# Placement of the scalar engine's store of the PLE product within the prologue, with semaphore declarations reflowed

A Trainium2 kernel in raw Bass, reviewed for correctness before it was run.

## The reference

~~~python
import math
import jax, jax.numpy as jnp
from jax import lax
import numpy as np
D_MODEL = 2048
BATCH = 1
SEQ = 512
DEPTH = 1
N_HEADS_A = 8
HEAD_DIM_A = 128
D_A = N_HEADS_A * HEAD_DIM_A
MOBA_BLOCK = 256
MOBA_TOPK = 3
Q_CHUNK = 32
N_BUCKETS = 32
MAX_DISTANCE = 128
N_HEADS_B = 8
QK_DIM_B = 128
V_DIM_B = 128
D_B_QK = N_HEADS_B * QK_DIM_B
D_B = N_HEADS_B * V_DIM_B
RET_CHUNK = 128
ROT_BASE = 10000.0
D_PLE = 256
EPS = 1e-6
SPLIT_SIZES = (D_A, D_A, D_A, D_A, D_B_QK, D_B_QK, D_B, D_B, D_MODEL, D_MODEL)
D_IN = sum(SPLIT_SIZES)
kernel_name = 'hybrid_moba_retention_gated_block'
def rms_norm(x, g):
    xf = x.astype(jnp.float32)
    y = xf * lax.rsqrt(jnp.mean(xf * xf, axis=-1, keepdims=True) + EPS)
    return (y * g.astype(jnp.float32)).astype(x.dtype)
def t5_bucket(n):
    max_exact = N_BUCKETS // 2
    nf = jnp.maximum(n, 1).astype(jnp.float32)
    large = max_exact + (jnp.log(nf / max_exact) / math.log(MAX_DISTANCE / max_exact)
                         * (N_BUCKETS - max_exact)).astype(jnp.int32)
    large = jnp.minimum(large, N_BUCKETS - 1)
    return jnp.where(n < max_exact, n, large)
def moba_attention(q, k, v, rel_bias):
    B, S, H, dh = q.shape
    f32 = jnp.float32
    L = MOBA_BLOCK
    nb = -(-S // L)
    s_pad = nb * L
    pad = ((0, 0), (0, s_pad - S), (0, 0), (0, 0))
    qh = jnp.pad(q.astype(f32), pad).transpose(0, 2, 1, 3)
    kb = jnp.pad(k.astype(f32), pad).transpose(0, 2, 1, 3).reshape(B, H, nb, L, dh)
    vb = jnp.pad(v.astype(f32), pad).transpose(0, 2, 1, 3).reshape(B, H, nb, L, dh)
    k_mean = jnp.mean(kb, axis=3)
    gate = jnp.einsum('bhsd,bhnd->bhsn', qh, k_mean)
    q_blk = jnp.arange(s_pad) // L
    past = jnp.arange(nb)[None, :] < q_blk[:, None]
    gate = jnp.where(past[None, None], gate, -jnp.inf)
    n_sel = max(1, min(MOBA_TOPK, nb - 1))
    top_val, top_idx = lax.top_k(gate, n_sel)
    sel_valid = jnp.isfinite(top_val)
    scale = dh ** -0.5
    rel_bias_t = rel_bias.astype(f32).T
    bi = jnp.arange(B)[:, None, None, None]
    hi = jnp.arange(H)[None, :, None, None]
    hi5 = jnp.arange(H)[None, :, None, None, None]
    ar_q = jnp.arange(Q_CHUNK)
    ar_l = jnp.arange(L)
    def chunk(c):
        q0 = c * Q_CHUNK
        qc = lax.dynamic_slice_in_dim(qh, q0, Q_CHUNK, axis=2)
        idx = lax.dynamic_slice_in_dim(top_idx, q0, Q_CHUNK, axis=2)
        valid = lax.dynamic_slice_in_dim(sel_valid, q0, Q_CHUNK, axis=2)
        qpos = q0 + ar_q
        k_sel = kb[bi, hi, idx]
        v_sel = vb[bi, hi, idx]
        s_sel = jnp.einsum('bhqd,bhqnld->bhqnl', qc, k_sel) * scale
        kpos_sel = idx[..., None] * L + ar_l
        dist_sel = qpos[None, None, :, None, None] - kpos_sel
        s_sel = s_sel + rel_bias_t[hi5, t5_bucket(jnp.maximum(dist_sel, 0))]
        s_sel = jnp.where(valid[..., None], s_sel, -jnp.inf)
        blk = q0 // L
        k_own = lax.dynamic_index_in_dim(kb, blk, axis=2, keepdims=False)
        v_own = lax.dynamic_index_in_dim(vb, blk, axis=2, keepdims=False)
        s_own = jnp.einsum('bhqd,bhld->bhql', qc, k_own) * scale
        dist_own = qpos[:, None] - (blk * L + ar_l)[None, :]
        s_own = s_own + rel_bias_t[:, t5_bucket(jnp.maximum(dist_own, 0))][None]
        s_own = jnp.where((dist_own >= 0)[None, None], s_own, -jnp.inf)
        logits = jnp.concatenate([s_sel.reshape(B, H, Q_CHUNK, n_sel * L), s_own], axis=-1)
        probs = jax.nn.softmax(logits, axis=-1)
        p_sel = probs[..., :n_sel * L].reshape(B, H, Q_CHUNK, n_sel, L)
        p_own = probs[..., n_sel * L:]
        return (jnp.einsum('bhqnl,bhqnld->bhqd', p_sel, v_sel)
                + jnp.einsum('bhql,bhld->bhqd', p_own, v_own))
    out = lax.map(chunk, jnp.arange(s_pad // Q_CHUNK))
    out = out.transpose(1, 0, 3, 2, 4).reshape(B, s_pad, H, dh)
    return out[:, :S]
def rotate_pairs(t, cos, sin):
    t2 = t.reshape(t.shape[:-1] + (t.shape[-1] // 2, 2))
    a, b = t2[..., 0], t2[..., 1]
    return jnp.stack([a * cos - b * sin, b * cos + a * sin], axis=-1).reshape(t.shape)
def retention(q, k, v):
    B, S, H, dk = q.shape
    dv = v.shape[-1]
    f32 = jnp.float32
    C = RET_CHUNK
    N = S // C
    pos = jnp.arange(S, dtype=f32)
    theta = 1.0 / (ROT_BASE ** jnp.linspace(0.0, 1.0, dk // 2, dtype=f32))
    ang = pos[:, None] * theta[None, :]
    cos, sin = jnp.cos(ang)[:, None, :], jnp.sin(ang)[:, None, :]
    q = rotate_pairs(q.astype(f32), cos, sin)
    k = rotate_pairs(k.astype(f32), cos, sin) * (dk ** -0.5)
    log_gamma = jnp.log(1.0 - 2.0 ** (-5.0 - jnp.arange(H, dtype=f32)))
    qc = q.reshape(B, N, C, H, dk).transpose(0, 3, 1, 2, 4)
    kc = k.reshape(B, N, C, H, dk).transpose(0, 3, 1, 2, 4)
    vc = v.astype(f32).reshape(B, N, C, H, dv).transpose(0, 3, 1, 2, 4)
    i = jnp.arange(C)
    diff = i[:, None] - i[None, :]
    decay_mask = jnp.where(diff >= 0,
                           jnp.exp(jnp.maximum(diff, 0).astype(f32) * log_gamma[:, None, None]),
                           0.0)
    inner = jnp.einsum('bhncd,bhnmd->bhncm', qc, kc) * decay_mask[None, :, None]
    o_inner = jnp.einsum('bhncm,bhnme->bhnce', inner, vc)
    zeta = jnp.exp((C - 1 - i).astype(f32)[None, :] * log_gamma[:, None])
    kv = jnp.einsum('bhncd,bhnce->bhnde', kc * zeta[None, :, None, :, None], vc)
    chunk_decay = jnp.exp(C * log_gamma)[None, :, None, None]
    def step(R, kv_n):
        return R * chunk_decay + kv_n, R
    _, R_prev = lax.scan(step, jnp.zeros((B, H, dk, dv), f32), kv.transpose(2, 0, 1, 3, 4))
    xi = jnp.exp((i + 1).astype(f32)[None, :] * log_gamma[:, None])
    o_cross = jnp.einsum('bhncd,nbhde->bhnce', qc * xi[None, :, None, :, None], R_prev)
    o = (o_inner + o_cross).reshape(B, H, S, dv)
    o = o * lax.rsqrt(jnp.mean(o * o, axis=-1, keepdims=True) + EPS)
    return o.transpose(0, 2, 1, 3)
def setup_inputs(seed: int = 0) -> dict:
    key = jax.random.key(seed)
    ks = jax.random.split(key, 13)
    f32 = jnp.float32
    nrm = lambda k, shape, s: jax.random.normal(k, shape, f32) * s
    return {
        'x': nrm(ks[0], (BATCH, SEQ, D_MODEL), 1.0),
        'p': nrm(ks[1], (DEPTH, BATCH, SEQ, D_PLE), 1.0),
        'g_mix': 1.0 + nrm(ks[2], (DEPTH, D_MODEL), 0.02),
        'w_in': nrm(ks[3], (DEPTH, D_MODEL, D_IN), D_MODEL ** -0.5),
        'w_a': nrm(ks[4], (DEPTH, D_A, D_MODEL), D_A ** -0.5),
        'w_b': nrm(ks[5], (DEPTH, D_B, D_MODEL), D_B ** -0.5),
        'w_out': nrm(ks[6], (DEPTH, D_MODEL, D_MODEL), D_MODEL ** -0.5),
        'g_ple': 1.0 + nrm(ks[7], (DEPTH, D_MODEL), 0.02),
        'w_ple_gate': nrm(ks[8], (DEPTH, D_MODEL, D_MODEL), D_MODEL ** -0.5),
        'w_ple_proj': nrm(ks[9], (DEPTH, D_PLE, D_MODEL), D_PLE ** -0.5),
        'rel_bias': nrm(ks[10], (N_BUCKETS, N_HEADS_A), 0.5),
        'g_final': 1.0 + nrm(ks[11], (D_MODEL,), 0.02),
    }
def reference(x, p, g_mix, w_in, w_a, w_b, w_out, g_ple, w_ple_gate, w_ple_proj, rel_bias, g_final):
    B, S, _ = x.shape
    split_at = [int(s) for s in np.cumsum(SPLIT_SIZES)[:-1]]
    for i in range(DEPTH):
        h = rms_norm(x, g_mix[i])
        proj = h @ w_in[i]
        q_a, k_a, v_a, z_a, q_b, k_b, v_b, z_b, g_a, g_b = jnp.split(proj, split_at, axis=-1)
        y_a = moba_attention(q_a.reshape(B, S, N_HEADS_A, HEAD_DIM_A),
                             k_a.reshape(B, S, N_HEADS_A, HEAD_DIM_A),
                             v_a.reshape(B, S, N_HEADS_A, HEAD_DIM_A), rel_bias)
        y_a = y_a.reshape(B, S, D_A).astype(x.dtype) * jax.nn.silu(z_a)
        y_b = retention(q_b.reshape(B, S, N_HEADS_B, QK_DIM_B),
                        k_b.reshape(B, S, N_HEADS_B, QK_DIM_B),
                        v_b.reshape(B, S, N_HEADS_B, V_DIM_B))
        y_b = y_b.reshape(B, S, D_B).astype(x.dtype) * jax.nn.silu(z_b)
        merged = jax.nn.sigmoid(g_a) * (y_a @ w_a[i]) + jax.nn.sigmoid(g_b) * (y_b @ w_b[i])
        x = x + merged @ w_out[i]
        hp = rms_norm(x, g_ple[i])
        x = x + jax.nn.sigmoid(hp @ w_ple_gate[i]) * (p[i] @ w_ple_proj[i])
    return rms_norm(x, g_final)
_drawn_inputs = setup_inputs
def setup_inputs(seed=0):
    import zlib
    import numpy as np
    out = dict(_drawn_inputs(seed))
    spreads = {}
    factors = {'g_mix': 4.705, 'g_ple': 8.0, 'rel_bias': 3.112, 'g_final': 2.905}
    for name, (base, spread) in spreads.items():
        noise = np.random.default_rng([zlib.crc32(name.encode()), seed]).standard_normal(out[name].shape)
        drawn = base * np.exp(spread * noise) if base else spread * noise
        out[name] = __import__('jax').numpy.asarray(drawn.astype(out[name].dtype))
    for name, factor in factors.items():
        out[name] = (out[name] * factor).astype(out[name].dtype)
    return out
~~~

## The kernel before

This version passed the check below.

Parts that the change does not touch are left out, as marked.

~~~python
from contextlib import ExitStack
import numpy as np
import concourse.bass as bass
from concourse import mybir
P = 128
S, D = 512, 2048
NH, DH = 8, 128
D_A = NH * DH
D_PLE = 256
EPS = 1e-6
BUCKETS, MAX_DISTANCE = 32, 128
BLOCK = 256
ROT_BASE = 10000.0
CH = 512
KT = D // P
KY = D_A // P
TT = S // P
NC_ = D // CH
RAW = 8
SPLIT = 4
LEAD = SPLIT - 1
GATES = 4 * D_A * 2
REV = 640
MASK = -1.0e30
BIG = 1.0e38
KP = D_PLE // P
HEAD0 = NC_ * KP
MERGE0 = HEAD0 + 2 * NH * KT
MERGE_STEPS = 2 * (KT + KY)
# ... lines 30 to 32 left out
STEPS = LAST0 + 2 * KT
F32, F32R = mybir.dt.float32, mybir.dt.float32r
ACT = mybir.ActivationFunctionType
ALU = mybir.AluOpType
AX = mybir.AxisListType
COPY = ACT.Copy
# ... lines 39 to 59 left out
def hybrid_block(nc, x, p, g_mix, w_in, w_a, w_b, w_out, g_ple, w_ple_gate, w_ple_proj, rel_bias,
# ... lines 61 to 70 left out
    bias_row = nc.dram_tensor("bias_row", [NH, REV], F32)
    bias_rep = nc.dram_tensor("bias_rep", [NH * P * REV + REV], F32)
    ple_kept = nc.dram_tensor("ple_kept", [S, D], F32)
# ... lines 74 to 84 left out
    yT_lo, _ = place("yT_lo", [P, KT, S], F32R)
    raw, _ = place("raw", [P, RAW, CH])
    w_hi, _ = place("w_hi", [P, SPLIT, CH], F32R)
    w_lo, _ = place("w_lo", [P, SPLIT, CH], F32R)
    pT_hi, _ = place("pT_hi", [P, 2, S], F32R)
    pT_lo, _ = place("pT_lo", [P, 2, S], F32R)
# ... lines 91 to 116 left out
    KIB = 1024
    assert region + 52 * KIB <= nc.sbuf_usable_end
    x_nat = at("x_nat", [P, TT, D], F32, region)
    p_nat = at("p_nat", [P, TT, D_PLE], F32, yT_at)
    onehot = at("onehot", [BUCKETS, REV], F32, yT_at + 4 * KIB)
    mask_row = at("mask_row", [NH, REV], F32, yT_at + 7 * KIB)
    bias_vec = at("bias_vec", [NH, REV], F32, yT_at + 10 * KIB)
    rel_sb = at("rel_sb", [BUCKETS, NH], F32, yT_at + 13 * KIB)
    q_sb = at("q_sb", [P, S], F32, region)
    k_sb = at("k_sb", [P, S], F32, region + 2 * KIB)
    v_sb = at("v_sb", [P, S], F32, region + 4 * KIB)
    z_half = at("z_half", [P, S], F32, region + 6 * KIB)
    z_tanh = at("z_tanh", [P, S], F32, region + 8 * KIB)
    probs = at("probs", [P, 10 * P], F32, region + 10 * KIB)
    v_last = at("v_last", [P, DH], F32, region + 15 * KIB)
    pT_last = at("pT_last", [P, P], F32, region + 15 * KIB + 512)
    probsT_hi = at("probsT_hi", [P, TT, S], F32R, region + 16 * KIB)
    probsT_lo = at("probsT_lo", [P, TT, S], F32R, region + 24 * KIB)
    q_hi = at("q_hi", [P, S], F32R, region + 32 * KIB)
    q_lo = at("q_lo", [P, S], F32R, region + 34 * KIB)
    k_hi = at("k_hi", [P, S], F32R, region + 36 * KIB)
    k_lo = at("k_lo", [P, S], F32R, region + 38 * KIB)
    v_hi = at("v_hi", [P, TT, DH], F32R, region + 40 * KIB)
    v_lo = at("v_lo", [P, TT, DH], F32R, region + 42 * KIB)
    table = at("table", [P, S], F32, region + 44 * KIB)
    y32 = at("y32", [P, S], F32, region + 46 * KIB)
    cos_sb = at("cos_sb", [P, S], F32, region + 48 * KIB)
    sin_sb = at("sin_sb", [P, S], F32, region + 50 * KIB)
    rot_cos = at("rot_cos", [P, S], F32, region + 16 * KIB)
    rot_sin = at("rot_sin", [P, S], F32, region + 18 * KIB)
    o_rms = at("o_rms", [P, S], F32, region + 20 * KIB)
    probs_hi = at("probs_hi", [P, 10 * P], F32R, region + 22 * KIB)
    probs_lo = at("probs_lo", [P, 10 * P], F32R, region + 27 * KIB)
    o_sq = at("o_sq", [P, S], F32, region + 38 * KIB)
    osq_hi = at("osq_hi", [P, S], F32R, region + 32 * KIB)
    osq_lo = at("osq_lo", [P, S], F32R, region + 34 * KIB)
    sq_junk = at("sq_junk", [P, D], F32, yT_at + 16 * KIB)
    ple_out = at("ple_out", [P, TT, D], F32, yT_at + 32 * KIB)
    merged = at("merged", [P, KT, S], F32, region)
    g_tanh = at("g_tanh", [P, 4, S], F32, region + 32 * KIB)
    x_res = at("x_res", [P, TT, D], F32, region)
    junk = at("junk", [P, CH], F32, region + 32 * KIB)
    pg_tanh = at("pg_tanh", [P, TT, CH], F32, region + 32 * KIB)
    ple = at("ple", [P, TT, D], F32, hT_at)
    gfin = at("gfin", [P, D], F32, hT_at + 32 * KIB)
    junk2 = at("junk2", [P, CH], F32, hT_at + 40 * KIB)
    with ExitStack() as ctx:
        bank = [ctx.enter_context(nc.psum_tensor(f"bank{i}", [P, CH], F32)) for i in range(8)]
        def sem(name):
            return ctx.enter_context(nc.semaphore(name))
        ident_landed, p_landed, x_landed = sem("ident_landed"), [sem(f"p_landed{c}") for c in range(KP)], [sem(f"x_landed{t}") for t in range(TT)]
        small_landed, rel_landed = sem("small_landed"), sem("rel_landed")
        sq_done, rms_done, inv_done, scaled = sem("sq_done"), sem("rms_done"), sem("inv_done"), sem("scaled")
        ones_set = sem("ones_set")
        bias_mm, bias_added, bias_stored, bias_spread = sem("bias_mm"), sem("bias_added"), sem("bias_stored"), sem("bias_spread")
        p_turned, p_hi, p_lo = sem("p_turned"), sem("p_hi"), sem("p_lo")
        x_turned, h_hi, h_lo = sem("x_turned"), sem("h_hi"), sem("h_lo")
        raw_landed = [sem(f"raw_landed{i}") for i in range(RAW)]
        hi_ready, lo_ready, step_done = sem("hi_ready"), sem("lo_ready"), sem("step_done")
        acc_done = sem("acc_done")
        bank_read = [sem(f"bank_read{j}") for j in range(4)]
        merge_read = [sem(f"merge_read{j}") for j in range(4)]
        v_turned, v_hi_ready, v_lo_ready = sem("v_turned"), sem("v_hi_ready"), sem("v_lo_ready")
        qk_hi, qk_lo = sem("qk_hi"), sem("qk_lo")
        w_hi_ready, w_lo_ready = sem("w_hi_ready"), sem("w_lo_ready")
        k_summed, k_mean_ready = sem("k_summed"), sem("k_mean_ready")
        scores_done, gate_finite, cap_ready = sem("scores_done"), sem("gate_finite"), sem("cap_ready")
        biased, max_ready, exp_done = sem("biased"), sem("max_ready"), sem("exp_done")
        inv_ready, probs_ready = sem("inv_ready"), sem("probs_ready")
        p_turn, pT_hi_ready, pT_lo_ready = sem("p_turn"), sem("pT_hi_ready"), sem("pT_lo_ready")
        zs_ready, table_landed, rot_landed = sem("zs_ready"), sem("table_landed"), sem("rot_landed")
        rot_cos_done, rot_sin_done, rotated = sem("rot_cos_done"), sem("rot_sin_done"), sem("rotated")
        pv_done, osq_ready, mean_done, root_ready = sem("pv_done"), sem("osq_ready"), sem("mean_done"), sem("root_ready")
        osq_split = sem("osq_split")
        oinv_ready, gated, y_ready, y_hi, y_lo = sem("oinv_ready"), sem("gated"), sem("y_ready"), sem("y_hi"), sem("y_lo")
        merged_ready, tanh_ready = sem("merged_ready"), sem("tanh_ready")
        m_hi, m_lo = sem("m_hi"), sem("m_lo")
        xres_landed, x1_sq = sem("xres_landed"), sem("x1_sq")
        ple_stored, ple_landed = sem("ple_stored"), sem("ple_landed")
        x1_turned, hp_hi, hp_lo = sem("x1_turned"), sem("hp_hi"), sem("hp_lo")
        sum1_ready, rms1_ready, inv1_ready, half1_ready = sem("sum1_ready"), sem("rms1_ready"), sem("inv1_ready"), sem("half1_ready")
        gfin_landed, pg_added, x2_ready, x2_sq = sem("gfin_landed"), sem("pg_added"), sem("x2_ready"), sem("x2_sq")
        x2_scaled = sem("x2_scaled")
        sum2_ready, rms2_ready, inv2_ready = sem("sum2_ready"), sem("rms2_ready"), sem("inv2_ready")
        out_ready, last_ready, out_stored = sem("out_ready"), sem("last_ready"), sem("out_stored")
        block = ctx.enter_context(nc.Block())
        def wait_sums(eng, j, group, last_step):
            if j < 3:
                eng.wait_ge(acc_done, group * 3 + (j + 1))
            else:
                eng.wait_ge(step_done, last_step + 1)
        def wait_last_sums(eng, t):
            if t % 2 == 0:
                eng.wait_ge(acc_done, 3 * (G_GATE + NC_ - 1) + t // 2 + 1)
            else:
                eng.wait_ge(step_done, LAST0 + (t // 2 + 1) * KT)
        G_HEAD = NC_
        G_MERGE = G_HEAD + 2 * NH
        G_OUT = G_MERGE + 4 * NC_
        G_GATE = G_OUT + NC_
        R_HEAD = NC_
        R_MERGE = R_HEAD + 2 * NH
        R_OUT = R_MERGE + 2 * NC_
        R_GATE = R_OUT + NC_
        def score_at(t):
            return P * (t * (t + 1) // 2)
        def decayed_at(t):
            return P * (t * TT - t * (t - 1) // 2)
        @block.sync
        def _(sp):
            sp.dma_start(ident[:, :], c_ident).then_inc(ident_landed, 16)
            def vectors():
                with nc.allow_non_contiguous_dma(reason="two [2048] vectors, once"):
                    sp.dma_start(gmix_col[:, :], g_mix.rearrange("l (c p) -> p (l c)", p=P)).then_inc(small_landed, 16)
                    sp.dma_start(gple_col[:, :], g_ple.rearrange("l (c p) -> p (l c)", p=P)).then_inc(small_landed, 16)
                sp.dma_start(rel_sb[:, :], rel_bias).then_inc(rel_landed, 16)
                sp.dma_start(onehot[:, :], c_onehot).then_inc(rel_landed, 16)
                sp.dma_start(mask_row[:, :], c_mask).then_inc(rel_landed, 16)
            def load(step_mod, step, src, waits=True, pairs=False):
                slot = step_mod % RAW
                if waits:
                    sp.wait_ge(lo_ready, step - (RAW - 1))
                dst = raw[:, slot, :].rearrange("p (t c) -> p t c", c=src.shape[-1])
                if pairs:
                    src = src.rearrange("(c two) t n -> two c (t n)", two=2)
                    dst = raw[:, slot, :]
                sp.dma_start(dst, src).then_inc(raw_landed[slot], 16)
            def head_weights(k, family, h):
                cols = W_in[k * P:(k + 1) * P, family * 4 * D_A:(family + 1) * 4 * D_A]
                return cols.rearrange("p (t c) -> p t c", t=4)[:, :, bass.ds(h * DH, DH)]
            def weights(W, k, n):
                return W[k * P:(k + 1) * P, bass.ds(n * CH, CH)].rearrange("p (t c) -> p t c", t=1)
            for n in range(NC_):
                for k in range(KP):
                    if n == 0:
                        sp.dma_start(p_nat[:, :, k * P:(k + 1) * P],
                                     p2d[:, k * P:(k + 1) * P].rearrange("(t p) d -> p t d", p=P)).then_inc(p_landed[k], 16)
                    load(KP * n + k, KP * n + k, weights(W_pp, k, n), waits=False)
            for t in range(TT):
                sp.dma_start(x_nat[:, t, :], x2d[t * P:(t + 1) * P, :]).then_inc(x_landed[t], 16)
            vectors()
            for k in range(KT):
                load(k, HEAD0 + k, head_weights(k, 0, 0))
            sp.wait_ge(bias_added, 2)
            sp.dma_start(bias_row[:, :], bias_vec[:, :]).then_inc(bias_stored, 16)
            sp.wait_ge(bias_stored, 16)
            sp.dma_start(bias_rep[0:NH * P * REV].rearrange("(h i r) -> h i r", h=NH, i=P),
                         bias_row[:, :].rearrange("h (i r) -> h i r", i=1).to_broadcast([NH, P, REV])
                         ).then_inc(bias_spread, 16)
            def bias_table(h):
                first = bias_rep[bass.ds(h * (P * REV) + (P - 1), P * (REV - 1))]
                return first.rearrange("(i r) -> i r", r=REV - 1)[:, 0:S]
            with sp.Fori(1, NH) as h:
                for k in range(KT):
                    load(k, h * KT + (HEAD0 + k), head_weights(k, 0, h))
                    if k == 2:
                        sp.wait_ge(x_turned, KT)
                        sp.wait_ge(bias_spread, 16)
                        sp.dma_start(table[:, :], bias_table(h - 1)).then_inc(table_landed, 16)
            for k in range(KT):
# ... lines 277 to 311 left out
            sp.wait_ge(step_done, GATE0)
            sp.wait_ge(ple_stored, 16 * NC_)
            for t in range(TT):
                sp.dma_start(ple[:, t, :], ple_kept[t * P:(t + 1) * P, :]).then_inc(ple_landed, 16)
            sp.dma_start(gfin[:, :], g_final.rearrange("(o d) -> o d", o=1).to_broadcast([P, D])
                         ).then_inc(gfin_landed, 16)
# ... lines 318 to 323 left out
            for t in range(TT):
                own = D - CH if t < 2 else D - 2 * CH
                ready = t + 1 if t < 2 else 2 * t
                for of_act in ((True, False) if t < 2 else (False, True)):
# ... lines 328 to 335 left out
        def _(pe):
# ... lines 337 to 365 left out
            low, high = bank[0:4], bank[4:8]
            pe.wait_ge(ident_landed, 16)
            for c in range(KP):
                pe.wait_ge(p_landed[c], 16)
                for t in range(TT):
                    mm = pe.transpose(bank[6 + c][:, t * P:(t + 1) * P], p_nat[:, t, c * P:(c + 1) * P], ident[:, :])
                mm.then_inc(p_turned, 1)
            for n in range(NC_):
                for k in range(KP):
                    if n == 0:
                        pe.wait_ge(p_hi, k + 1)
                        pe.wait_ge(p_lo, k + 1)
                    step = n * KP + k
                    natural_step(step, step, high if n % 2 else low, pT_hi[:, k, :], pT_lo[:, k, :], k == 0,
                                 k == KP - 1, lambda t: pe.wait_ge(bank_read[t], n - 1) if n > 1 else None)
            pe.wait_ge(rel_landed, 48)
            for i in range(2):
                half = slice(i * REV // 2, (i + 1) * REV // 2)
                pe.wait_ge(bank_read[i], NC_ - 1)
                pe.matmul(bank[i][0:NH, 0:REV // 2], rel_sb[:, :], onehot[:, half],
                          start=True, stop=True).then_inc(bias_mm, 1)
            def turn_x(c):
                if c >= 4:
# ... lines 389 to 401 left out
            def attention(k, J):
# ... lines 403 to 405 left out
                if k == 1:
# ... lines 407 to 409 left out
                    for i in range(2):
                        pe.matmul(high[0][:, CH - 2 + i:CH - 1 + i], q_sb[:, (2 + i) * P:(3 + i) * P], k_mean[:, :],
                                  start=True, stop=True)
                    pe.matmul(high[0][:, 0:P], q_sb[:, 0:P], k_sb[:, 0:P], start=True, stop=True
# ... lines 414 to 472 left out
            def head_group(G, job):
                def free(j):
                    pe.wait_ge(bank_read[j], G + R_HEAD)
                for k in range(KT):
                    if isinstance(G, int) and G == 0:
                        if k == 0:
                            pe.wait_ge(bias_added, 2)
                        pe.wait_ge(h_hi, k + 1)
                        pe.wait_ge(h_lo, k + 1)
# ... lines 482 to 521 left out
            def turn_x1(n, i):
# ... lines 523 to 528 left out
                for t in range(TT):
                    mm = pe.transpose(high[i][:, t * P:(t + 1) * P],
                                      x_res[:, t, n * CH + i * P:n * CH + (i + 1) * P], ident[:, :])
                mm.then_inc(x1_turned, 1)
            def out_chunk(n, job):
# ... lines 534 to 574 left out
        def tile_landed(eng, mod, step):
            use = step // RAW * 16 if isinstance(step, int) else (step - mod) * (16 // RAW)
            eng.wait_ge(raw_landed[mod], use + 16)
        def parts_free(eng, step):
            if not (isinstance(step, int) and step < SPLIT):
                eng.wait_ge(step_done, step - (SPLIT - 1))
        def raw_view(tile, pairs):
            return tile.rearrange("p (j c two) -> p j two c", j=4, two=2) if pairs else tile
        def split_view(tile, pairs):
            return tile.rearrange("p (j two c) -> p j two c", j=4, two=2) if pairs else tile
        @block.scalar
        def _(act):
            def split_hi(mod, step, pairs=False):
                if isinstance(step, int) and step >= STEPS:
                    return
                mod = mod % RAW
                tile_landed(act, mod, step)
                parts_free(act, step)
                act.activation(split_view(w_hi[:, mod % SPLIT, :], pairs), raw_view(raw[:, mod, :], pairs), COPY
                               ).then_inc(hi_ready, 1)
            def x_rms(t):
                act.wait_ge(x_landed[t], 16)
                act.activation(sq_junk[:, :], x_nat[:, t, :], ACT.Square, accum_out=sq_x[:, t:t + 1]).then_inc(sq_done, 1)
                act.wait_ge(sq_done, t + 1)
                act.activation(rms_x[:, t:t + 1], sq_x[:, t:t + 1], ACT.Sqrt, bias=eps_col[:, :], scale=1.0 / D
                               ).then_inc(rms_done, 1)
            for c in range(KP):
                split_hi(c, c)
                act.wait_ge(p_turned, c + 1)
                act.activation(pT_hi[:, c, :], bank[6 + c][:, :], COPY).then_inc(p_hi, 1)
            for k in range(KP, LEAD):
                split_hi(k, k)
            act.wait_ge(ones_set, 2)
            for n in range(NC_):
                for k in range(KP):
                    step = n * KP + k
                    split_hi(step + LEAD, step + LEAD)
                if n == 1:
                    x_rms(1)
                if n == 2:
                    x_rms(3)
                for t in (0, 1):
                    wait_sums(act, t, n, None)
                    act.activation(ple_out[:, t, n * CH:(n + 1) * CH], bank[4 * (n % 2) + t][:, :], COPY, scale=0.5
                                   ).then_inc(bank_read[t], 1)
                if n == 0:
                    x_rms(0)
                if n == 1:
                    x_rms(2)
            for n in range(NC_):
                for t in range(TT):
                    act.wait_ge(bank_read[t], n + 1)
                act.dma_start(ple_kept[:, n * CH:(n + 1) * CH].rearrange("(t p) c -> p t c", p=P),
                              ple_out[:, :, n * CH:(n + 1) * CH]).then_inc(ple_stored, 16)
            def h_part(c):
                act.wait_ge(x_turned, c + 1)
                act.wait_ge(small_landed, 32)
                act.activation(hT_hi[:, c, :], bank[4 + c % 4][:, :], COPY, scale=gmix_col[:, c:c + 1]).then_inc(h_hi, 1)
            def part_hi(src, dst):
                act.activation(dst, src, COPY).then_inc(qk_hi, 1)
            def values_hi(J):
                act.wait_ge(v_turned, J + 1)
                act.activation(v_hi[:, :, :].rearrange("p t d -> p (t d)"), bank[7][:, :], COPY).then_inc(v_hi_ready, 1)
            def attention(k, J):
                if k == 0:
                    act.wait_ge(bank_read[0], J + (R_HEAD + 1))
                    part_hi(q_sb[:, :], q_hi[:, :])
                    act.wait_ge(bank_read[1], J + (R_HEAD + 1))
                    part_hi(k_sb[:, :], k_hi[:, :])
                if k == 1:
                    values_hi(J)
                for t in range(TT):
                    if k == 4 + t:
                        act.wait_ge(max_ready, J * TT + (t + 1))
                        a, n = score_at(t), (t + 1) * P
                        act.activation(probs[:, a:a + n], probs[:, a:a + n], ACT.Exp, bias=neg_max[:, t:t + 1],
                                       accum_out=row_sum[:, t:t + 1]).then_inc(exp_done, 1)
                    if k == 9 + t:
                        act.wait_ge(p_turn, J * TT + (t + 1))
                        act.activation(probsT_hi[:, 0:t + 1, t * P:(t + 1) * P],
                                       bank[4 + t][:, 0:(t + 1) * P].rearrange("p (k q) -> p k q", q=P), COPY
                                       ).then_inc(pT_hi_ready, 1)
                y_part(k, J)
            def y_part(k, J):
                if k == 15:
                    act.wait_ge(y_ready, J + 2)
                    act.activation(yT_hi[:, bass.ds(J, 1), :].rearrange("p j s -> p (j s)"), y32[:, :], COPY).then_inc(y_hi, 1)
            def retention(k, J):
                b = J - NH
                if k == 1:
                    values_hi(J)
                    act.wait_ge(rotated, b * 2 + 2)
                    part_hi(q_sb[:, :], q_hi[:, :])
                if k == 2:
                    act.wait_ge(rotated, b * 2 + 3)
                    part_hi(k_sb[:, :], k_hi[:, :])
                for i in range(2):
                    if k == 6 + i:
                        act.wait_ge(probs_ready, J * TT + (2 * i + 2))
                        cols = slice(decayed_at(2 * i), decayed_at(2 * i + 2))
                        act.activation(probs_hi[:, cols], probs[:, cols], COPY).then_inc(w_hi_ready, 1)
                if k == 10:
                    act.wait_ge(pv_done, J + 1)
                    act.activation(o_sq[:, :], bank[4][:, :], ACT.Square).then_inc(osq_ready, 1)
                    act.activation(osq_hi[:, :], bank[4][:, :], ACT.Square).then_inc(osq_ready, 1)
                if k == 12:
                    act.wait_ge(mean_done, J - (NH - 1))
                    act.activation(o_rms[:, :], bank[5][:, :], ACT.Sqrt, bias=eps_col[:, :]).then_inc(root_ready, 1)
                y_part(k, J)
            def head_group(G, job, pairs, next_pairs):
                first = isinstance(G, int) and G == 0
                for k in range(KT):
                    split_hi(k + LEAD, G * KT + (HEAD0 + k + LEAD), pairs if k + LEAD < KT else next_pairs)
                    job(k)
                wait_sums(act, 0, G + G_HEAD, None)
                if not first:
                    act.wait_ge(scores_done, G * TT)
                act.activation(q_sb[:, :], bank[0][:, :], COPY, scale=float(DH) ** -0.5).then_inc(bank_read[0], 1)
                wait_sums(act, 2, G + G_HEAD, None)
                if not first:
                    act.wait_ge(v_turned, G)
                act.activation(v_sb[:, :], bank[2][:, :], COPY).then_inc(bank_read[2], 1)
                act.wait_ge(bank_read[3], G + (R_HEAD + 1))
                if not first:
                    act.wait_ge(zs_ready, G)
                act.activation(z_tanh[:, :], z_half[:, :], ACT.Tanh).then_inc(tanh_ready, 1)
            for c in range(4):
                h_part(c)
            head_group(0, lambda k: h_part(k + 4) if k + 4 < KT else None, False, False)
            with act.Fori(1, NH - 1) as h:
                head_group(h, lambda k: attention(k, h - 1), False, False)
            head_group(NH - 1, lambda k: attention(k, NH - 2), False, True)
            head_group(NH, lambda k: attention(k, NH - 1), True, True)
            with act.Fori(NH + 1, 2 * NH - 1) as G:
                head_group(G, lambda k: retention(k, G - 1), True, True)
            head_group(2 * NH - 1, lambda k: retention(k, 2 * NH - 2), True, False)
            def merge_group(n, base, job):
                first_chunk = isinstance(n, int) and n == 0
                for k in range(KT):
                    split_hi(k + LEAD, base + (k + LEAD))
                    job(k)
                for j in range(4):
                    wait_sums(act, j, n * 4 + G_MERGE, base + (KT - 1))
                    if not first_chunk:
                        act.wait_ge(merged_ready, n * 4 + (j - 3))
                    act.activation(g_tanh[:, j, :], bank[j][:, :], ACT.Tanh, scale=0.5).then_inc(bank_read[j], 1)
                for k in range(KY + KT):
                    split_hi(k + LEAD, base + (KT + k + LEAD))
                for j in range(4):
                    wait_sums(act, j, n * 4 + (G_MERGE + 2), base + (2 * KT + KY - 1))
                    act.wait_ge(merge_read[j], n * 2 + 1)
                    act.activation(g_tanh[:, j, :], bank[j][:, :], ACT.Tanh, scale=0.5).then_inc(bank_read[j], 1)
                for k in range(KY):
                    split_hi(k + LEAD, base + (2 * KT + KY + k + LEAD))
                if isinstance(n, int) and n == NC_ - 1:
                    for c in range(4):
                        merged_part(c)
            merge_group(0, MERGE0, lambda k: retention(k, 2 * NH - 1))
            def merged_part(c):
                act.wait_ge(merged_ready, c + 1)
                if c == 0:
                    act.wait_ge(step_done, OUT0 - KY)
                act.activation(hT_hi[:, c, :], merged[:, c, :], COPY, scale=0.5).then_inc(m_hi, 1)
            def hp_part(c):
                act.wait_ge(x1_turned, c + 1)
                act.activation(yT_hi[:, c, :], bank[4 + c % 4][:, :], COPY, scale=gple_col[:, c:c + 1]).then_inc(hp_hi, 1)
            def x1_square(n, t):
                act.wait_ge(bank_read[t], R_OUT + n + 1)
                if n or t:
                    act.wait_ge(x1_sq, n * TT + t)
                act.activation(junk[:, :], x_res[:, t, n * CH:(n + 1) * CH], ACT.Square,
                               accum_out=sq1[:, t, n:n + 1]).then_inc(x1_sq, 1)
            with act.Fori(1, NC_ - 1) as n:
                merge_group(n, n * MERGE_STEPS + MERGE0, lambda k: None)
            merge_group(NC_ - 1, (NC_ - 1) * MERGE_STEPS + MERGE0, lambda k: None)
            for n in range(NC_):
                for k in range(KT):
                    split_hi(k + LEAD, OUT0 + n * KT + k + LEAD)
# ... lines 753 to 765 left out
            def x2_square(t, n):
                if t or not (isinstance(n, int) and n == 0):
                    act.wait_ge(x2_sq, n * TT + t)
                act.wait_ge(x2_ready, n * TT + (t + 1))
                act.activation(junk2[:, :], x_res[:, t, bass.ds(n * CH, CH)], ACT.Square,
                               accum_out=sq2[:, t, bass.ds(n, 1)]).then_inc(x2_sq, 1)
            def gate_chunk(n):
                first = isinstance(n, int) and n == 0
                for k in range(KT):
                    split_hi(k + LEAD, n * KT + (GATE0 + k + LEAD))
                    if first:
# ... lines 777 to 780 left out
                        if k == 6:
                            act.wait_ge(sum1_ready, 1)
                            act.activation(rms1[:, :], sum1[:, :], ACT.Sqrt, bias=eps_col[:, :], scale=1.0 / D
                                           ).then_inc(rms1_ready, 1)
                    elif k in (1, 4, 7, 10):
                        x2_square(k // 3, n - 1)
                for t in range(TT):
                    if first:
                        act.wait_ge(half1_ready, 1)
                    else:
                        act.wait_ge(x2_ready, n * TT + (t - 3))
# ... lines 792 to 807 left out
            def last_scale(t):
                act.wait_ge(inv2_ready, t + 1)
                act.wait_ge(x2_scaled, last * TT)
                chunks = slice(0, (last if t < 2 else last - 1) * CH)
                act.activation(x_res[:, t, chunks], x_res[:, t, chunks], COPY, scale=inv2[:, t:t + 1]
                               ).then_inc(out_ready, 1)
# ... lines 814 to 840 left out
        def _(dve):
# ... lines 842 to 855 left out
            def x_scale(t):
# ... lines 857 to 859 left out
                dve.tensor_scalar(x_nat[:, t, :], x_nat[:, t, :], inv_x[:, t:t + 1], None, ALU.mult).then_inc(scaled, 1)
            for c in range(KP):
                split_lo(c, c)
                dve.wait_ge(p_hi, c + 1)
                dve.tensor_tensor(pT_lo[:, c, :], bank[6 + c][:, :], pT_hi[:, c, :].bitcast(F32), ALU.subtract
                                  ).then_inc(p_lo, 1)
            for k in range(KP, LEAD):
                split_lo(k, k)
            for n in range(NC_):
                for k in range(KP):
                    split_lo(n * KP + k + LEAD, n * KP + k + LEAD)
                if n in (1, 2):
                    x_scale(2 * (n - 1))
                for t in (2, 3):
                    wait_sums(dve, t, n, n * KP + KP - 1)
                    dve.tensor_scalar(ple_out[:, t, n * CH:(n + 1) * CH], bank[4 * (n % 2) + t][:, :], 0.5, None, ALU.mult
                                      ).then_inc(bank_read[t], 1)
                if n in (1, 2):
                    x_scale(2 * n - 1)
            for i in range(2):
                half = slice(i * REV // 2, (i + 1) * REV // 2)
                dve.wait_ge(bias_mm, i + 1)
                dve.tensor_tensor(bias_vec[:, half], bank[i][0:NH, 0:REV // 2], mask_row[:, half], ALU.add
                                  ).then_inc(bias_added, 1)
            def h_part(c):
                dve.wait_ge(h_hi, c + 1)
# ... lines 886 to 907 left out
            def attention(k, J):
# ... lines 909 to 920 left out
                if k == 2:
                    dve.wait_ge(scores_done, J * TT + 1)
                    dve.tensor_scalar(finite[:, :], bank[4][:, CH - 2:CH], 0.0, 0.0, ALU.mult, ALU.is_equal
                                      ).then_inc(gate_finite, 1)
                    dve.wait_ge(gate_finite, J + 1)
# ... lines 926 to 1022 left out
            head_group(0, lambda k: h_part(k + 4) if k + 4 < KT else None, False, False)
            dve.wait_ge(ple_stored, 16 * NC_)
            with dve.Fori(1, NH - 1) as h:
                head_group(h, lambda k: attention(k, h - 1), False, False)
# ... lines 1027 to 1070 left out
            for n in range(NC_):
# ... lines 1072 to 1081 left out
                for t in range(TT):
                    wait_sums(dve, t, G_OUT + n, OUT0 + n * KT + KT - 1)
                    chunk = x_res[:, t, n * CH:(n + 1) * CH]
                    dve.tensor_tensor(chunk, bank[t][:, :], chunk, ALU.add).then_inc(bank_read[t], 1)
            def x2_times_g(t, n):
                dve.wait_ge(x2_sq, n * TT + (t + 1))
                chunk = x_res[:, t, bass.ds(n * CH, CH)]
                dve.tensor_tensor(chunk, chunk, gfin[:, bass.ds(n * CH, CH)], ALU.mult).then_inc(x2_scaled, 1)
            def x2(t, n):
                dve.wait_ge(bank_read[t], n + (R_GATE + 1))
                dve.scalar_tensor_tensor(out=pg_tanh[:, t, :], in0=pg_tanh[:, t, :], scalar=1.0,
                                         in1=ple[:, t, bass.ds(n * CH, CH)], op0=ALU.add, op1=ALU.mult
                                         ).then_inc(pg_added, 1)
                dve.wait_ge(pg_added, n * TT + (t + 1))
                chunk = x_res[:, t, bass.ds(n * CH, CH)]
                dve.tensor_tensor(chunk, chunk, pg_tanh[:, t, :], ALU.add).then_inc(x2_ready, 1)
            def gate_chunk(n):
                first = isinstance(n, int) and n == 0
                for k in range(KT):
                    split_lo(k + LEAD, n * KT + (GATE0 + k + LEAD))
                    if first:
                        if k in (4, 7, 10, 13):
                            hp_part((NC_ - 1) * 4 + (k - 4) // 3)
                        if k == 5:
                            dve.wait_ge(x1_sq, NC_ * TT)
                            dve.tensor_reduce(sum1[:, :], sq1[:, :, :], AX.X, ALU.add).then_inc(sum1_ready, 1)
                        if k == 8:
                            dve.wait_ge(rms1_ready, 1)
                            dve.reciprocal(inv1[:, :], rms1[:, :]).then_inc(inv1_ready, 1)
                            dve.wait_ge(inv1_ready, 1)
                            dve.tensor_scalar(half1[:, :], inv1[:, :], 0.5, None, ALU.mult).then_inc(half1_ready, 1)
                    else:
                        x2_of_chunk(k, n - 1)
# ... lines 1115 to 1131 left out
            def last_scale(t):
                dve.wait_ge(inv2_ready, t + 1)
                dve.scalar_tensor_tensor(out=x_res[:, t, last * CH:], in0=x_res[:, t, last * CH:], scalar=inv2[:, t:t + 1],
                                         in1=gfin[:, last * CH:], op0=ALU.mult, op1=ALU.mult).then_inc(last_ready, 1)
                if t >= 2:
                    chunk = x_res[:, t, (last - 1) * CH:last * CH]
                    dve.tensor_scalar(chunk, chunk, inv2[:, t:t + 1], None, ALU.mult).then_inc(last_ready, 1)
            for k in range(KT):
# ... lines 1140 to 1160 left out
INPUTS = ["x", "p", "g_mix", "w_in", "w_a", "w_b", "w_out", "g_ple", "w_ple_gate", "w_ple_proj", "rel_bias",
          "g_final"]
def kernel(**inputs):
# ... lines 1164 to 1169 left out
    for name, a in given.items():
        arrays[f"in_{name}"] = a
        args[name] = nc.dram_tensor(f"in_{name}", a.shape, mybir.dt.from_np(a.dtype), kind="ExternalInput").ap()
    out = nc.dram_tensor("out", inputs["x"].shape, F32, kind="ExternalOutput").ap()
# ... lines 1174 to 1177 left out
~~~

## The change

The halved PLE projection is kept in `ple_out` and stored to `ple_kept` in DRAM by four DMAs that the scalar engine issues. The change lets that engine first drain the first four transposed chunks of x into `hT_hi`, which the tensor engine is waiting for, and issue the stores afterwards, just before the first head group. The store is not needed until much later, so it should leave the critical path of the prologue. The long lines of semaphore declarations are also split, with no change of name or order.

~~~diff
--- before.py
+++ after.py
@@ -163,13 +163,16 @@
     with ExitStack() as ctx:
         bank = [ctx.enter_context(nc.psum_tensor(f"bank{i}", [P, CH], F32)) for i in range(8)]
         def sem(name):
             return ctx.enter_context(nc.semaphore(name))
-        ident_landed, p_landed, x_landed = sem("ident_landed"), [sem(f"p_landed{c}") for c in range(KP)], [sem(f"x_landed{t}") for t in range(TT)]
+        ident_landed = sem("ident_landed")
+        p_landed = [sem(f"p_landed{c}") for c in range(KP)]
+        x_landed = [sem(f"x_landed{t}") for t in range(TT)]
         small_landed, rel_landed = sem("small_landed"), sem("rel_landed")
         sq_done, rms_done, inv_done, scaled = sem("sq_done"), sem("rms_done"), sem("inv_done"), sem("scaled")
         ones_set = sem("ones_set")
-        bias_mm, bias_added, bias_stored, bias_spread = sem("bias_mm"), sem("bias_added"), sem("bias_stored"), sem("bias_spread")
+        bias_mm, bias_added = sem("bias_mm"), sem("bias_added")
+        bias_stored, bias_spread = sem("bias_stored"), sem("bias_spread")
         p_turned, p_hi, p_lo = sem("p_turned"), sem("p_hi"), sem("p_lo")
         x_turned, h_hi, h_lo = sem("x_turned"), sem("h_hi"), sem("h_lo")
         raw_landed = [sem(f"raw_landed{i}") for i in range(RAW)]
         hi_ready, lo_ready, step_done = sem("hi_ready"), sem("lo_ready"), sem("step_done")
@@ -193,9 +196,10 @@
         m_hi, m_lo = sem("m_hi"), sem("m_lo")
         xres_landed, x1_sq = sem("xres_landed"), sem("x1_sq")
         ple_stored, ple_landed = sem("ple_stored"), sem("ple_landed")
         x1_turned, hp_hi, hp_lo = sem("x1_turned"), sem("hp_hi"), sem("hp_lo")
-        sum1_ready, rms1_ready, inv1_ready, half1_ready = sem("sum1_ready"), sem("rms1_ready"), sem("inv1_ready"), sem("half1_ready")
+        sum1_ready, rms1_ready = sem("sum1_ready"), sem("rms1_ready")
+        inv1_ready, half1_ready = sem("inv1_ready"), sem("half1_ready")
         gfin_landed, pg_added, x2_ready, x2_sq = sem("gfin_landed"), sem("pg_added"), sem("x2_ready"), sem("x2_sq")
         x2_scaled = sem("x2_scaled")
         sum2_ready, rms2_ready, inv2_ready = sem("sum2_ready"), sem("rms2_ready"), sem("inv2_ready")
         out_ready, last_ready, out_stored = sem("out_ready"), sem("last_ready"), sem("out_stored")
@@ -620,13 +624,8 @@
                 if n == 0:
                     x_rms(0)
                 if n == 1:
                     x_rms(2)
-            for n in range(NC_):
-                for t in range(TT):
-                    act.wait_ge(bank_read[t], n + 1)
-                act.dma_start(ple_kept[:, n * CH:(n + 1) * CH].rearrange("(t p) c -> p t c", p=P),
-                              ple_out[:, :, n * CH:(n + 1) * CH]).then_inc(ple_stored, 16)
             def h_part(c):
                 act.wait_ge(x_turned, c + 1)
                 act.wait_ge(small_landed, 32)
                 act.activation(hT_hi[:, c, :], bank[4 + c % 4][:, :], COPY, scale=gmix_col[:, c:c + 1]).then_inc(h_hi, 1)
@@ -699,8 +698,13 @@
                     act.wait_ge(zs_ready, G)
                 act.activation(z_tanh[:, :], z_half[:, :], ACT.Tanh).then_inc(tanh_ready, 1)
             for c in range(4):
                 h_part(c)
+            for n in range(NC_):
+                for t in range(TT):
+                    act.wait_ge(bank_read[t], n + 1)
+                act.dma_start(ple_kept[:, n * CH:(n + 1) * CH].rearrange("(t p) c -> p t c", p=P),
+                              ple_out[:, :, n * CH:(n + 1) * CH]).then_inc(ple_stored, 16)
             head_group(0, lambda k: h_part(k + 4) if k + 4 < KT else None, False, False)
             with act.Fori(1, NH - 1) as h:
                 head_group(h, lambda k: attention(k, h - 1), False, False)
             head_group(NH - 1, lambda k: attention(k, NH - 2), False, True)
~~~

## The check

The check is the build for the chip, then a run in the instruction-level simulator with its race detector on. The run must end, and the outputs must be finite and agree with the reference within bounds. The ways it can end:

A. it passes
B. a data race: two accesses to the same memory (SBUF, PSUM or DRAM) that nothing orders, a PSUM bank conflict among them
C. a semaphore race: a wait that different increments can meet, or an increment or clear that is not ordered with a wait and can change what the wait sees
D. deadlock or hang: instructions wait on each other for ever, whether the build finds the cycle, the simulator stops, or the run times out
E. NaN or inf turns up in an output or on the way
F. wrong values: finite, but they differ from the reference by more than the check allows
G. a read of memory that was never written or still holds another tile's data, or an access out of bounds
H. the build refuses the kernel: no space, an operand or instruction that the hardware rules do not allow, or a check of the builder such as low-precision accumulation
I. the chip stops the program with an error

## The review, before the run

The declarations keep the same names, count and creation order. The only real change is on the scalar queue: `h_part(0..3)` now runs before the four waits-and-stores instead of after them.

**`ple_out`, writers against the store.** Chunks t = 0, 1 are written by the scalar engine and t = 2, 3 by the vector engine, each with `.then_inc(bank_read[t], 1)`. Directly before store n the code still has `act.wait_ge(bank_read[t], n + 1)` for all four t. Each `bank_read[t]` gets exactly NC_ = 4 increments in the PLE loop, so the waits for 1 to 4 can be met.

They must not be met by a foreign increment. The fifth one comes at the end of head group 0. That needs all KT = 16 steps of the head, and the scalar engine has split only the first LEAD = 3 of them at this point. The rest are split inside `head_group(0, ...)`, after the stores. No later increment can reach these waits.

**`ple_out`, the store against the next owner.** `ple_out` is 4·2048·4 B = 32 KiB at `yT_at + 32 * KIB`, which is the space of `yT_lo`. The stores are issued later, so this is the place that deserves the least trust.

The vector engine holds `dve.wait_ge(ple_stored, 16 * NC_)` after head group 0 and before the first `attention`, the first job that can write `yT_lo`. The wait is for 64, the sum of all four stores, so completions in any order are safe. The scalar engine's own `y_part` writes `yT_hi`, the lower 32 KiB. `p_nat`, `onehot`, `mask_row`, `bias_vec`, `rel_sb` and `sq_junk` all end by `yT_at` + 24 KiB. `h_part` writes `hT_hi`, which does not overlap `ple_out`.

**`ple_kept`.** It is read back only after `sp.wait_ge(ple_stored, 16 * NC_)` and `sp.wait_ge(step_done, GATE0)`. This is unchanged.

**PSUM without the earlier waits.** Previously the scalar engine had seen `bank_read[2]` and `bank_read[3]` at 4 before reading banks 6 and 7 in `h_part`. Now it has not. `h_part` still waits `x_turned` ≥ c + 1, and the transpose behind that signal writes bank 4 + c. The tensor engine must already order that write after the n = 3 drain of the same bank. The lines inside `turn_x` are not shown, but the earlier version needed the same order for its own write. The vector engine's drain is therefore ordered before the scalar read through the tensor engine.

**Deadlock.** `h_part(0..3)` needs `x_turned` up to 4 and `small_landed` at 32.
- On the sync queue, `vectors()` comes before any load that waits; the eight PLE loads use `waits=False` and fill the eight raw slots exactly.
- On the tensor engine, the bias matmuls need `rel_landed` at 48 and `bank_read[0]`, `bank_read[1]` at 3.
- The transposes need `scaled`, whose norm work is finished in the PLE loops.
- None of these depends on `ple_stored`. Its two visible waiters are the vector engine after head group 0 and the sync engine near GATE0.
- `turn_x` for c ≥ 4 needs earlier chunks drained. The stores between chunks 3 and 4 wait only for `bank_read` counts that depend on neither, so no cycle forms.

**The DMA and its producer on the same engine.** The waits on `bank_read[0]` and `bank_read[1]` are for increments attached to the scalar engine's own activations. The DMA therefore starts on completed data, not merely on queue order.

**Other points.** `h_part` takes c as a parameter and no visible lambda captures the loop's n, so moving the Python loop changes no closure. `gmix_col` is guarded by `small_landed`. DMA shapes, dtypes and 128-partition patterns are the same. No arithmetic changed, so the values stay as they were.

Chances: A 95%, B 2%, C 1%, D 1%, E 0%, F 0.5%, G 0.5%, H 0%, I 0%.

Forecast: A

## The result

The version passed the check.

## Which parts matter

Each of these was run through the same check:

- the change without its part at lines 167 to 167 (from `ident_landed, p_landed, x_landed = sem("ident_landed"), [sem(f"p_lande`) of the kernel before: passed the check
- the change without its part at lines 171 to 171 (from `bias_mm, bias_added, bias_stored, bias_spread = sem("bias_mm"), sem("b`) of the kernel before: passed the check
- the change without its part at lines 197 to 197 (from `sum1_ready, rms1_ready, inv1_ready, half1_ready = sem("sum1_ready"), s`) of the kernel before: passed the check

## Why

Only one part of the change alters the program: on the scalar queue, the four stores of `ple_out` now follow `h_part(0)` to `h_part(3)`. The three reflowed declarations keep names, count and order. Leaving out each one passed as well, so they play no part. All three of those runs contain the move.

**Store against its writers.** Tiles t = 0 and 1 are written by the scalar engine and t = 2 and 3 by the vector engine. Each write carries `.then_inc(bank_read[t], 1)`, and the waits moved with the stores: `act.wait_ge(bank_read[t], n + 1)`. The PLE loop raises each count to NC_ = 4, and the waits run from 1 to 4. The fifth increment belongs to the drain of head group 0. That drain needs 16 head steps. At the new place the scalar engine has split steps 0 to 10 only. With HEAD0 = 8 that is three head steps, so no foreign increment can meet these waits.

**Store against the next owner.** `ple_out` begins at `yT_at + 32 * KIB`. By the shapes this is the space of `yT_lo`, if `yT_hi` lies at `yT_at`; that declaration is left out. A later store could meet a new writer, but `dve.wait_ge(ple_stored, 16 * NC_)` stands before the vector engine's `dve.Fori(1, NH - 1)`, where its `attention` jobs start. The wait is for 64, the whole sum of four stores. The scalar engine's `y_part` writes `yT_hi` only. A wait for 48 would have been a slip: the Trainium skill's page on DMA says that engines finish independently, so a partial sum does not tell which store has landed (not run).

**Read of banks 4 to 7.** The scalar engine used to pass the `bank_read` waits before its first `h_part`; now it reads the banks first. What guards the read is `act.wait_ge(x_turned, c + 1)`. The stores were never upstream of the transposes for c < 4 in any line shown, so the tensor engine must hold those writes back until the n = 3 drain by its own waits. Those lines of `turn_x` are left out. The pass with the race detector on supports that they suffice.

**Progress.** In code order the scalar engine has `h_part(0..3)`, then the stores, then `head_group(0, ...)`. The vector engine has `head_group(0, ...)`, then the wait on `ple_stored`. The sync engine issues `vectors()` before its first load that waits, so `small_landed` can reach 32. Nothing printed makes `x_turned` or `small_landed` need `ple_stored`; the lines that raise `x_turned` are left out, and the pass shows that the stores were reached.

A larger move would most likely have closed a cycle. Suppose the stores stood after the scalar engine's `act.Fori(1, NH - 1)`. In code order the vector engine's wait on `ple_stored` comes before its own loop, and the scalar loop comes before the stores. The scalar engine would wait inside its loop for work the vector engine does only after that wait (not run).

**What is not settled.** No run shows whether the move saves time. No run drops the `bank_read` waits at the new place; if `turn_x` waits on the same counts, the order may already come through `x_turned`. Which wait does the work there is open.

## On a chip

The pass shows ordering and values in the simulator; no run on a chip is shown, and neither is any gain in time. By the Trainium skill's page on PSUM, two engines on one bank and quadrant at once raise an error on the chip, so the ordering of the scalar engine's `h_part` reads after the vector engine's drains of banks 6 and 7 matters there as well.

## The review in hindsight

The forecast was right. The deciding step was to follow the moved store in both directions. Before it, `act.wait_ge(bank_read[t], n + 1)` moved along with it and could not be met by a later increment. After it, `dve.wait_ge(ple_stored, 16 * NC_)` still stands ahead of the next owner of the bytes.

The review also looked at what the move took away, namely that the scalar engine no longer sees `bank_read[2]` and `bank_read[3]` at 4 before it reads banks 6 and 7. It argued that the earlier version needed the tensor engine to hold the transposes back anyway. That is an inference about left-out lines, said as such, and the pass agrees with it.

The identity of the space with `yT_lo`, and the claim that `attention` is the first writer of it, also rest on lines that are left out. The review states these two more firmly than the print allows, but nothing in the runs speaks against them.

## What to carry to other kernels

When a DMA store is moved later in a queue, check that its producer waits still stand ahead of it, that no later increment can meet them, and that the next writer of its source still waits for the full completion count. Check also what the moved waits used to order for the instructions that now run ahead of them. For progress, list every waiter on the store's semaphore and confirm that nothing now placed before the store needs work behind one of those waiters.
